# A change to a kernel

A Trainium2 kernel in Tile. Each change is traced through the code before it is run; then its result is given, and at the end why.

## The inputs

From the reference program:

~~~python
D_MODEL = 1024
BATCH = 1
SEQ = 1024
DEPTH = 1
DEC_BATCH = 1
DEC_SEQ = 32
PAST_LEN = 128
CHUNK = 64
N_PAST_CHUNKS = 8
ATT_HEADS = 8
ATT_HEAD_DIM = 64
ATT_WIDTH = ATT_HEADS * ATT_HEAD_DIM
MAX_REL = 256
REL_SIZE = MAX_REL + CHUNK
M_HEADS = 4
M_HEAD_DIM = 128
M_WIDTH = M_HEADS * M_HEAD_DIM
CONV_W = 4
D_FF = -(-8 * D_MODEL // (3 * 256)) * 256
IN_WIDTH = 3 * ATT_WIDTH + 4 * M_WIDTH + 2 * M_HEADS + 2 * D_MODEL
EPS = 1e-6
NEG = -1e30
kernel_name = 'hybrid_stream_bandattn_mlstm_step'
_drawn_inputs = setup_inputs
def setup_inputs(seed: int = 0) -> dict:
    key = jax.random.key(seed)
    ks = jax.random.split(key, 32)
    f32 = jnp.float32
    D = D_MODEL
    def nrm(k, shape, scale):
        return jax.random.normal(k, shape, f32) * scale
    pc = min(N_PAST_CHUNKS * CHUNK, PAST_LEN)
    b_if = jnp.concatenate([
        nrm(ks[14], (DEPTH, M_HEADS), 0.1),
        jnp.linspace(3.0, 6.0, M_HEADS, dtype=f32)[None, :] + nrm(ks[15], (DEPTH, M_HEADS), 0.1),
    ], axis=-1)
    return {
        'x_prompt': nrm(ks[0], (BATCH, SEQ, D), 1.0),
        'x_sample': nrm(ks[1], (DEC_BATCH, DEC_SEQ, D), 1.0),
        'cache_k': nrm(ks[2], (DEPTH, DEC_BATCH, pc, ATT_HEADS, ATT_HEAD_DIM), 1.0),
        'cache_v': nrm(ks[3], (DEPTH, DEC_BATCH, pc, ATT_HEADS, ATT_HEAD_DIM), 1.0),
        'state_conv': nrm(ks[4], (DEPTH, DEC_BATCH, CONV_W - 1, 2 * M_WIDTH), 1.0),
        'state_C': nrm(ks[5], (DEPTH, DEC_BATCH, M_HEADS, M_HEAD_DIM, M_HEAD_DIM), 1.0),
        'state_n': nrm(ks[6], (DEPTH, DEC_BATCH, M_HEADS, M_HEAD_DIM), 1.0),
        'state_m': nrm(ks[7], (DEPTH, DEC_BATCH, M_HEADS), 1.0),
        'c_prompt': nrm(ks[8], (BATCH, D), 1.0),
        'c_sample': nrm(ks[9], (DEC_BATCH, D), 1.0),
        'w_ada': nrm(ks[10], (DEPTH, D, 6 * D), 0.5 * D ** -0.5),
        'b_ada': nrm(ks[11], (DEPTH, 6 * D), 0.02),
        'g_mix': 1.0 + nrm(ks[12], (DEPTH, D), 0.02),
        'w_in': nrm(ks[13], (DEPTH, D, IN_WIDTH), D ** -0.5),
        'b_if': b_if,
        'conv_w': nrm(ks[16], (DEPTH, CONV_W, 2 * M_WIDTH), CONV_W ** -0.5),
        'conv_b': nrm(ks[17], (DEPTH, 2 * M_WIDTH), 0.02),
        'rel_bias': nrm(ks[18], (DEPTH, ATT_HEADS, REL_SIZE), 0.5),
        'mh_gain': 1.0 + nrm(ks[19], (DEPTH, M_WIDTH), 0.02),
        'w_br_att': nrm(ks[20], (DEPTH, ATT_WIDTH, D), ATT_WIDTH ** -0.5),
        'w_br_mlstm': nrm(ks[21], (DEPTH, M_WIDTH, D), M_WIDTH ** -0.5),
        'w_out': nrm(ks[22], (DEPTH, D, D), D ** -0.5),
        'g_ffn': 1.0 + nrm(ks[23], (DEPTH, D), 0.02),
        'w_gate_up': nrm(ks[24], (DEPTH, D, 2 * D_FF), D ** -0.5),
        'w_down': nrm(ks[25], (DEPTH, D_FF, D), D_FF ** -0.5),
        'g_final': 1.0 + nrm(ks[26], (D,), 0.02),
    }
def setup_inputs(seed=0):
    import zlib
    import numpy as np
    out = dict(_drawn_inputs(seed))
    spreads = {}
    factors = {'cache_k': 3.1, 'rel_bias': 4.908, 'mh_gain': 28.668, 'g_ffn': 8.0, 'g_final': 7.47}
    for name, (base, spread) in spreads.items():
        noise = np.random.default_rng([zlib.crc32(name.encode()), seed]).standard_normal(out[name].shape)
        drawn = base * np.exp(spread * noise) if base else spread * noise
        out[name] = jnp.asarray(drawn.astype(out[name].dtype))
    for name, factor in factors.items():
        out[name] = (out[name] * factor).astype(out[name].dtype)
    return out
~~~

## The kernel

This version passes the check below. Parts that the changes do not touch are left out, as marked.

~~~python
from contextlib import ExitStack
import concourse.bass as bass
import concourse.tile as tile
from concourse import mybir
from concourse.masks import make_identity
from concourse._compat import with_exitstack
F32 = mybir.dt.float32
F32R = mybir.dt.float32r
BF16 = mybir.dt.bfloat16
AF = mybir.ActivationFunctionType
ALU = mybir.AluOpType
ENG = mybir.EngineType
PSUM = bass.MemoryType.PSUM
DRAM = bass.MemoryType.DRAM
P = 128
# ... lines 16 to 21 left out
KD = D // P
H = 8
DH = 64
# ... lines 25 to 33 left out
QA, KA, VA, QM, KM, VM, OM, GT, GA, GM = 0, 512, 1024, 1536, 2048, 2560, 3072, 3584, 3592, 4616
R_ADA, R_GMIX, R_GFFN, R_GAIN, R_CW, R_CB, R_C = 0, 48, 56, 64, 68, 100, 108
PASSES = ((0, 0), (1, 0), (0, 1))
ROWS = ((slice(0, DH), slice(DH, P)), (slice(DH, P), slice(0, DH)))
def col_segments(lo, hi):
    out = []
    if lo < S:
        out.append((0, lo, min(hi, S)))
    if hi > S:
        out.append((1, max(lo, S), hi))
    return out
class Weights:
    def __init__(self):
        self.blocks = []
        self.loaded = self.split_n = self.done = 0
        self.ahead = 2
        self.hold = None
    def add(self, block):
        self.blocks.append(block)
    def advance(self):
# ... lines 54 to 57 left out
        while True:
            room = self.split_n < min(n, self.done + self.ahead) and self.split_n < self.loaded - (self.loaded < n)
            if room and blocks[self.split_n] is self.hold:
# ... lines 61 to 65 left out
            elif self.loaded < min(n, self.split_n + 3):
                x = blocks[self.loaded]
                x[3] = x[0]()
                self.loaded += 1
            else:
                return
    def load(self, n):
        while self.loaded < n:
            x = self.blocks[self.loaded]
            x[3] = x[0]()
            self.loaded += 1
    def use(self, w):
        self.advance()
        assert any(w is x for x in self.blocks[self.done:self.split_n])
# ... lines 80 to 82 left out
class Side:
# ... lines 84 to 86 left out
    def start(self, gen, steps, ticks, delay=0):
        job = [gen, steps / ticks, -delay * steps / ticks]
        self.jobs.append(job)
# ... lines 90 to 111 left out
def hybrid_stream_step(
# ... lines 113 to 115 left out
    c_prompt, c_sample, w_ada, b_ada, g_mix, w_in, b_if, conv_w, conv_b, rel_row,
# ... lines 117 to 120 left out
):
    nc = tc.nc
    dbg = dbg or {}
    pe, act, dve, pool, sp = nc.tensor, nc.scalar, nc.vector, nc.gpsimd, nc.sync
    xp, xs_in = x_prompt[0], x_sample[0]
    w_in, w_ada, w_out, w_down = w_in[0], w_ada[0], w_out[0], w_down[0]
    w_bra, w_brm, w_gu = w_br_att[0], w_br_mlstm[0], w_gate_up[0]
    cp = ctx.enter_context(tc.tile_pool(name="const", bufs=1))
    slots = ctx.enter_context(tc.tile_pool(name="slots", bufs=16))
    wraw = ctx.enter_context(tc.tile_pool(name="wraw", bufs=3))
# ... lines 131 to 140 left out
    def nm(s):
        uid[0] += 1
        return f"{s}_{uid[0]}"
    def slot(shape, dt=F32):
        return slots.tile(shape, dt, tag="s", name=nm("s"))
    def tmpt(shape=(P, T), dt=F32):
        return tmp.tile(list(shape), dt, tag="t", name=nm("t"))
    def mmt():
        return mm.tile([P, 512], F32, tag="mm", name=nm("mm"))
    def ps_s():
        return ps.tile([P, 1024], F32, tag="S", name=nm("psS"))
    def ps_t():
        return ps.tile([P, 1024], F32, tag="PT", name=nm("psT"))
    def ps_v():
        return ps.tile([P, 512], F32, tag="pv", name=nm("psV"))
    def f(ap):
        return ap.bitcast(F32)
    side = Side()
    W = Weights()
    ident = cp.tile([P, P], F32, name="ident")
    make_identity(nc, ident)
    ones = cp.tile([P, 2], F32, name="ones")
    pool.memset(ones, 1.0)
    rows2 = cp.tile([P, 2], F32, name="rows2")
    pool.memset(rows2, 0.0)
    pool.memset(rows2[:DH, 0:1], 1.0)
    pool.memset(rows2[DH:, 1:2], 1.0)
# ... lines 168 to 174 left out
            act.dma_start(prow[row:row + src.shape[-1] // P], src.rearrange("o (r c) -> (o r) c", c=P))
        act.dma_start(prow[R_CW:R_CW + 32], conv_w.rearrange("o j (r c) -> (o j r) c", c=P))
    for i in range(KD):
        if i % 2 == 0:
            xt = slot([P, 2, D])
            xtok += [xt[:, 0], xt[:, 1]]
        sp.dma_start(xtok[i], xp[i * P:(i + 1) * P])
        if i == 3:
            param_loads()
    xsm = tmpt((TS, D))
    sp.dma_start(xsm, xs_in)
    NR = R_C + 16
    cols = cp.tile([P, NR], F32, name="cols")
    csil = cp.tile([P, KD, 2], F32, name="csil")
    cmix = cp.tile([P, 2, KD], F32, name="cmix")
    def param_cols():
        pt = ps_v()
        pe.transpose(pt[:, :NR], prow[:NR], ident[:NR, :NR])
        dve.tensor_copy(cols, pt[:, :NR])
        act.activation(csil, cols[:, R_C:R_C + 16].rearrange("p (c k) -> p k c", c=2), AF.Silu)
        for c in range(2):
            pool.tensor_copy(cmix[:DH, c], csil[:DH, :, c])
            pool.tensor_copy(cmix[DH:, c], csil[DH:, :, 1 - c])
    def bc2(ap):
        return ap.unsqueeze(1).to_broadcast([P, 2, KD])
    def bcast_cols(dst, col, widths, base):
        at, i = base, 0
        while i < len(widths):
            pt = mmt()
            o, start = 0, at
            while i < len(widths) and o + widths[i] <= 512:
                n = widths[i]
                pe.matmul(pt[:, o:o + n], col[:n, i:i + 1].to_broadcast([n, P]), ident[:n, :n],
                          start=True, stop=True)
                o += n
                i += 1
            act.activation(dst[:, start:start + o], pt[:, :o], AF.Copy)
            at += o
    ssq = cp.tile([P, NB], F32, name="ssq")
    pool.memset(ssq, 1.0)
    rstd = cp.tile([P, NB], F32, name="rstd")
    xres = dr.tile([KD, P, T], F32, name="xres")
    xTs, xns = [], []
    for j in range(KD):
        if j % 2 == 0:
# ... lines 220 to 231 stand in the diff
        junk = tmpt((P, D), BF16)
        dve.tensor_tensor_reduce(junk[:n], src, src, 1.0, 0.0, ALU.mult, ALU.add, ssq[:n, i:i + 1])
    def x_transposes(g, j):
        pt = mmt()
        for i in range(4):
            pe.transpose(pt[:, i * P:(i + 1) * P], xtok[g * 4 + i][:, j * P:(j + 1) * P], ident)
        act.activation(xTs[j][:, g * 512:(g + 1) * 512], pt, AF.Copy)
    for g in range(2):
        for i in range(4):
            square_sum(g * 4 + i)
        for j in range(KD):
            if g == 1 and j == 2:
                param_cols()
            x_transposes(g, j)
    square_sum(8)
    for j0 in range(0, KD, 4):
        pt = mmt()
        for j in range(j0, j0 + 4):
            pe.transpose(pt[:, (j - j0) * TS:(j - j0 + 1) * TS], xsm[:, j * P:(j + 1) * P], ident[:TS, :TS])
        for j in range(j0, j0 + 4):
            act.activation(xTs[j][:, S:T], pt[:, (j - j0) * TS:(j - j0 + 1) * TS], AF.Copy)
# ... lines 253 to 268 stand in the diff
                if k == 0:
                    dve.tensor_scalar(acv[c], was[k][:, :NV * P], csil[:, k, c:c + 1], None, op0=ALU.mult)
                else:
                    dve.scalar_tensor_tensor(acv[c], was[k][:, :NV * P], csil[:, k, c:c + 1], acv[c],
# ... lines 273 to 288 stand in the diff
        if i:
            dve.scalar_tensor_tensor(s1, s1, 1.0, bc2(cols[:, R_GMIX:R_GMIX + 8]), op0=ALU.add, op1=ALU.mult)
    hs = []
    def scaled_x(j, lo=0, hi=T):
        if j % 2 == 0 and lo == 0:
# ... lines 294 to 310 stand in the diff
            scaled_x(j + 1) if j + 1 < KD else None
            low_h(j)
            return
# ... lines 314 to 322 stand in the diff
    def wsplit_tile():
        return wsp.tile([P, 2, 4, P], F32R, tag="wsp", name=nm("wsp"))
    def split_to(dst, src, eng=dve):
        act.activation(dst[:, 0], src, AF.Copy)
        eng.tensor_tensor(dst[:, 1], src, f(dst[:, 0]), op=ALU.subtract)
    def weight(parts, nk, uses=3, home=None):
        def load():
            raw = wraw.tile([P, KD, P], F32, tag="wraw", name=nm("wraw"))
            k = 0
            for src in parts:
                n = src.shape[0] // P
                sp.dma_start(raw[:, k:k + n], src.rearrange("(k p) c -> p k c", p=P))
                k += n
            return raw
        def split(raw):
            if home is slots:
                t = slot([P, 2, KD, P], F32R)
                wt = [t[:, :, :4], t[:, :, 4:]]
            else:
                wt = [wsplit_tile() for _ in range(0, nk, 4)]
            for i, t in enumerate(wt):
                n = min(4, nk - 4 * i)
                split_to(t[:, :, :n], raw[:, 4 * i:4 * i + n], pool if (W.done or home is slots) and not hm_n[1] else dve)
            return wt
        return [load, split, uses, None, 0 if home is slots else -(-nk // 4)]
    def unit(w, w0, xt, lo, hi, last=True):
        wt = W.use(w)
        pt = mmt()
        n = len(xt)
        for k in range(n):
            for q, (a, b) in enumerate(PASSES):
                pe.matmul(pt[:, :hi - lo], wt[(w0 + k) // 4][:, a, (w0 + k) % 4], xt[k][:, b, lo:hi],
                          start=(k == 0 and q == 0), stop=(k == n - 1 and q == 2))
            if k % 2 == 0 and k:
                side.flush(1)
            if k % 2 == 1:
                side.tick()
        if last:
# ... lines 361 to 371 stand in the diff
        W.split_n = 2
    def first_units(ws):
        for k in range(KD):
            first_h(k)
            if k == 0:
                S, PT = ps_s(), ps_t()
# ... lines 378 to 383 stand in the diff
                W.advance()
# ... lines 385 to 393 stand in the diff
        for w, pt in zip(ws, pts):
            first[id(w)] = [p[:, :hi - lo] for p, (lo, hi) in zip(pt, TILES)]
            for _ in TILES:
                W.used(w)
    def units(w):
        done = first.get(id(w))
        for t, (lo, hi) in enumerate(TILES):
            yield lo, hi, done[t] if done else unit(w, 0, hs, lo, hi)
    gp_cm = tc.tile_pool(name="gates", bufs=1)
    gp = gp_cm.__enter__()
    att_cm = tc.tile_pool(name="att", bufs=2)
    ap_ = att_cm.__enter__()
    ya_d = dr.tile([4, P, T], F32, name="ya_d")
    rb_d = dr.tile([H, P, FLEN], F32, name="rb_d")
    g_d = dr.tile([16, P, T], F32, name="g_d")
    m_d = dr.tile([NC, P], F32, name="m_d")
    def w_cols(c0, home=None):
        return weight([w_in[:, c0:c0 + P]], KD, 3, home)
    plan = []
    att_q, att_k, att_v, vst_t, kf_t, vf_t = {}, {}, {}, {}, {}, {}
    def k_block(hp):
        w = w_cols(KA + hp * P)
        def run():
            kt = att_k[hp] = slot([P, 2, T], F32R)
            kf = ap_.tile([P, T - 512], F32, tag="kf", name=nm("kf"), bufs=1)
            for lo, hi, pt in units(w):
                for hh, (u, v) in enumerate(ROWS):
                    act.activation(kt[u, hh, lo:hi], pt[u], AF.Copy)
                a = max(lo, 512)
                if a < hi:
                    act.activation(kf[:, a - 512:hi - 512], pt[:, a - lo:], AF.Copy)
                for hh, (u, v) in enumerate(ROWS):
                    dve.tensor_tensor(kt[v, hh, lo:hi], pt[u], f(kt[u, hh, lo:hi]), op=ALU.subtract)
            W.advance()
            side.later += [lambda: None, lambda: k_tail(hp, kf), lambda: sample_tail(kf[:, 512:], new_k_s, hp)]
        run.w = w
        return run
    def k_tail(hp, kf):
        pt = mmt()
        for i in range(4):
            pe.transpose(pt[:, i * P:(i + 1) * P], kf[:, i * P:(i + 1) * P], ident)
        put_tokens(pt, new_k_p, hp)
    def sample_tail(src, out, hp):
        pt = mmt()
        pe.transpose(pt[:TS, :P], src, ident)
        stg = ap_.tile([P, 4, P], F32, tag="stg", name=nm("stg"), bufs=2)
        dve.tensor_copy(stg[:TS, 0], pt[:TS, :P])
        sp.dma_start(out[0, 0].rearrange("t h d -> t (h d)")[:, hp * P:(hp + 1) * P], stg[:TS, 0])
        return stg[:TS, 0]
    def put_tokens(pt, out, hp):
        stg = ap_.tile([P, 4, P], F32, tag="stg", name=nm("stg"), bufs=2)
        act.activation(stg, pt.rearrange("p (i c) -> p i c", i=4), AF.Copy)
        act.dma_start(out[0, 0].rearrange("(i p) h d -> p i (h d)", p=P)[:, :, hp * P:(hp + 1) * P], stg)
    def v_block(hp):
        w = w_cols(VA + hp * P)
        def run():
# ... lines 450 to 454 left out
            W.advance()
            side.later += [lambda: v_tail(hp, vf, 0), lambda: None, lambda: v_tail(hp, vf, 1), lambda: None,
                           lambda: v_sample(hp, vf)]
            if hp == 0:
                side.later.append(lambda: cache_kv(ckv))
        run.w = w
        return run
    def split_heads(dst, src, eng=None):
        hi, lo = (dst[:, :, :, 0], dst[:, :, :, 1]) if len(dst.shape) == 5 else (dst[:, :, 0], dst[:, :, 1])
        if eng is None:
# ... lines 465 to 467 left out
        dve.tensor_tensor(lo, src, f(hi), op=ALU.subtract)
    def v_tail(hp, vf, g):
        if g == 0:
            att_v[hp] = slot([P, KD, 2, 2, DH], F32R)
# ... lines 472 to 478 left out
    def v_sample(hp, vf):
        vst = vst_t[hp] = ap_.tile([TS, 2, 2, DH], F32R, tag="vst", name=nm("vst"))
        stg = sample_tail(vf[:, S:T], new_v_s, hp)
        split_heads(vst, stg.rearrange("p (h d) -> p h d", h=2), dve)
    def low_queries(hp, lo, hi):
        for hh, (u, v) in enumerate(ROWS):
            dve.tensor_tensor(q_low[0][u, hh, lo:hi], q_raw[hp][u, lo:hi], f(att_q[hp][u, hh, lo:hi]), op=ALU.subtract)
    def q_block(hp):
        w = w_cols(QA + hp * P, None if hp else slots)
        def run():
            qt = att_q[hp] = slot([P, 2, T], F32R)
            raw = q_raw[hp] = tmpt()
            if hp == 0:
# ... lines 492 to 495 left out
                q_low.append(ql)
            for lo, hi in TILES:
                pt = unit(w, 0, hs, lo, hi)
                act.activation(raw[:, lo:hi], pt, AF.Copy, scale=DH ** -0.5)
                for hh, (u, v) in enumerate(ROWS):
                    act.activation(qt[u, hh, lo:hi], pt[u], AF.Copy, scale=DH ** -0.5)
# ... lines 502 to 507 left out
    def gate_block(g, j):
        w = w_cols((GA, GM)[g] + j * P)
        def run():
            raw = tmpt()
            for lo, hi in TILES:
                pt = unit(w, 0, hs, lo, hi)
                act.activation(raw[:, lo:hi], pt, AF.Copy)
            sp.dma_start(g_d[2 * j + g], raw)
# ... lines 516 to 526 left out
    def cache_kv(ckv):
        t = slot([P, 2, 2, 512], F32R)
        cv = t[:, 0].rearrange("p s c -> p (s c)").rearrange("p (h s d) -> p h s d", s=2, d=DH)
# ... lines 530 to 536 left out
        for hh, (u, v) in enumerate(ROWS):
            dve.tensor_tensor(ck[v, hh], pt4[u], f(ck[u, hh]), op=ALU.subtract)
        split_heads(cv, ckv[:, 1].rearrange("p (h d) -> p h d", d=DH), dve)
        ckv_t.extend([ck, cv])
    def rel_bias_tile(h):
        bt = ap_.tile([P, WIN], F32, tag="bias", name=nm("bias"))
# ... lines 543 to 547 left out
    def attention(hp):
# ... lines 549 to 557 left out
        def scores(it):
# ... lines 559 to 562 left out
            sc = ps_s()
            st = ap_.tile([P, WIN], F32, tag="st", name=nm("st"), bufs=3)
            mx = ap_.tile([P, 4], F32, tag="mx", name=nm("mx"), bufs=4)
# ... lines 566 to 586 left out
            act.activation(st[:n, :w], st[:n, :w], AF.Exp, bias=mx[:n, 1:2], scale=-1.0, accum_out=mx[:n, 2:3])
# ... lines 588 to 591 left out
        def transposed(st, n, w):
            pT = ps_t()
            pv = ap_.tile([P, 2, WIN], F32R, tag="pT", name=nm("pT"))
# ... lines 595 to 605 left out
        def low_part(pT, pv, cuts):
            for m, a, b in cuts:
                dve.tensor_tensor(pv[:m, 1, a:b], pT[:m, a:b], f(pv[:m, 0, a:b]), op=ALU.subtract)
        def values(it, pv, w):
            hh, qi = it
            hd = slice(hh * DH, (hh + 1) * DH)
            if qi % 2 == 0:
                yps[0] = ps_v()
# ... lines 614 to 626 left out
            if qi % 2 == 1 or qi == 8:
                q4 = yp[:, :i * 2 * c].rearrange("p (i s c) -> p i s c", i=i, s=2)
                y = yaT[hd, a:a + i * c].rearrange("p (i c) -> p i c", i=i)
                act.activation(y, q4[DH:, :, 0], AF.Copy)
                dve.tensor_tensor(y, q4[:DH, :, 0], y, op=ALU.add)
                dve.tensor_tensor(y, q4[:DH, :, 1], y, op=ALU.add)
# ... lines 633 to 683 left out
    def vm_block(pr):
        wd = 256 + (8 if pr == 0 else 0)
        def load():
            raw = slot([P, KD, 264])
            sp.dma_start(raw[:, :, :256],
                         w_in[:, VM + pr * 256:VM + (pr + 1) * 256].rearrange("(k p) c -> p k c", p=P))
            if pr == 0:
                sp.dma_start(raw[:, :, 256:264], w_in[:, GT:GT + 8].rearrange("(k p) c -> p k c", p=P))
            return raw
        def split(raw):
            wh, wl = slot([P, KD, 264], F32R), slot([P, KD, 264], F32R)
            def piece(k):
                h, r = wh[:, k:k + 2, :wd], raw[:, k:k + 2, :wd]
                act.activation(h, r, AF.Copy)
                pool.tensor_tensor(wl[:, k:k + 2, :wd], r, f(h), op=ALU.subtract)
            side.later += [lambda k=k: piece(k) for k in range(0, KD, 2)]
            return wh, wl
        w = [load, split, NB, None, 0]
        def run():
# ... lines 703 to 705 left out
            for i in range(NB):
                whl = W.use(w)
                n = P if i < 8 else TS
                pt = mmt()
                for k in range(KD):
                    for q, (a, b) in enumerate(PASSES):
                        pe.matmul(pt[:n, :wd], hs[k][:, a, i * P:i * P + n], whl[b][:, k, :wd],
# ... lines 713 to 717 left out
                W.used(w)
# ... lines 719 to 722 left out
            W.advance()
            if pr == 0:
                gate_jobs.append(side.start(gate_math(), 1, 1))
# ... lines 726 to 730 left out
    def gate_math():
# ... lines 732 to 751 left out
        dve.scalar_tensor_tensor(lf, fx, 0.0, acc, op0=ALU.min, op1=ALU.subtract)
# ... lines 753 to 763 left out
        dve.tensor_tensor(cs, GT9[:, :, 0:4], bcs, op=ALU.subtract)
# ... lines 765 to 804 left out
        pe.matmul(pt[:NC, 0:1], mrow[:, 3], ones[:1, 0:1], start=True, stop=True)
# ... lines 806 to 810 left out
        act.activation(WI, M, AF.Exp, bias=mcol[:, 0:1], scale=-1.0)
# ... lines 812 to 814 left out
        act.activation(WS, cT, AF.Exp, bias=mcol[:, 1:2])
# ... lines 816 to 825 left out
        pe.matmul(pt[:, 3 * NC:4 * NC], WI[:, P - 1:P].to_broadcast([NC, P]), ident[:NC, :NC],
                  start=True, stop=True)
        dve.tensor_copy(wc, pt[:, :4 * NC].rearrange("p (a c) -> p a c", a=4))
    def conv_block(b):
        w = w_cols(QM + b * P)
        def run():
            h = b % MH
            if qk[h] is None:
# ... lines 834 to 837 left out
            for lo, hi in TILES:
                pt = unit(w, 0, hs, lo, hi)
                for c, x, y in col_segments(lo, hi):
                    act.activation(xin[:, x + 3 + 3 * c:y + 3 + 3 * c], pt[:, x - lo:y - lo], AF.Copy)
            W.advance()
            conv_jobs.append(side.start(conv_tail(b, xin, qk[h][:, b // 4]), 4, 10))
# ... lines 844 to 846 left out
    def conv_tail(b, xin, dst):
        cuts = ((dst[:, 0:S], 0, S), (dst[:, S:T], S + 3, TS))
        for o, x0, n in cuts:
            act.activation(o, xin[:, x0:x0 + n], AF.Identity, bias=cols[:, R_CB + b:R_CB + b + 1],
# ... lines 851 to 864 left out
    def mlstm(pr):
# ... lines 866 to 869 left out
        C = mp.tile([P, 2, P + 1], F32, tag="C", name=nm("C"), bufs=3)
        pool.memset(C, 0.0)
        st = {"C": C}
        Cs = mp.tile([P, 2, P + 1], F32, tag="Cs", name=nm("Cs"))
# ... lines 874 to 884 left out
        def first(i):
            n = P if i < 8 else TS
            t0 = i * P
            mb = mp.tile([P, 2, P], F32, tag="mb", name=nm("mb"), bufs=3)
# ... lines 889 to 891 left out
            pa = ps_s()
# ... lines 893 to 896 left out
            Wt = mp.tile([P, 2, P], F32, tag="W", name=nm("W"), bufs=3)
            for hh in range(2):
                r = r0 + hh
                dve.scalar_tensor_tensor(Wt[:n, hh, :n], mb[:n, hh, :n], gw[:n, 5, r:r + 1], maskbig[:n, :n],
                                         op0=ALU.subtract, op1=ALU.max)
            act.activation(Wt[:n, :, :n], Wt[:n, :, :n], AF.Exp, scale=-1.0)
            kw = mp.tile([P, 2, P], F32, tag="kw", name=nm("kw"))
# ... lines 904 to 911 left out
        def second(i, Wt, kw, n, t0):
# ... lines 913 to 918 left out
            pn, pc = ps_t(), ps_v()
# ... lines 920 to 926 left out
            num = mp.tile([P, 2, P + 1], F32, tag="num", name=nm("num"), bufs=4)
# ... lines 928 to 931 left out
            Cn = mp.tile([P, 2, P + 1], F32, tag="C", name=nm("C"), bufs=3)
# ... lines 933 to 938 left out
            dn = mp.tile([P, 4, 2], F32, tag="dn", name=nm("dn"), bufs=3)
# ... lines 940 to 943 left out
            sq = mp.tile([P, P], F32, tag="sq", name=nm("sq"))
# ... lines 945 to 962 left out
        for i in range(NB + 3):
# ... lines 964 to 974 left out
            if 0 <= i - 1 < NB:
                _, Wt, kw, n, t0 = a.pop(i - 1)
# ... lines 977 to 982 left out
    def ada_tile():
        return gp.tile([P, 512], F32, tag="wa", name=nm("wa"), bufs=2)
# ... lines 985 to 990 left out
    def ada_rest():
        for ch in range(8):
# ... lines 993 to 1005 left out
            pool.tensor_scalar(swapped[:DH], ac[DH:, 1], 1.0, 1.0, op0=ALU.mult, op1=ALU.mult)
            pool.tensor_scalar(swapped[DH:], ac[:DH, 1], 1.0, 1.0, op0=ALU.mult, op1=ALU.mult)
# ... lines 1008 to 1015 left out
            dve.tensor_tensor(amod2[:, ch // 2, :, (ch % 2) * 4:(ch % 2 + 1) * 4],
                              pt[:, :8].rearrange("p (k c) -> p c k", c=2),
                              cols[:, r0:r0 + 4].unsqueeze(1).to_broadcast([P, 2, 4]), op=ALU.add)
# ... lines 1019 to 1024 left out
    def om_block(b):
        w = w_cols(OM + b * P)
        def run():
            if b % 2 == 0:
                om[b // 2] = slot([P, 2, T])
            for lo, hi in TILES:
                pt = unit(w, 0, hs, lo, hi)
# ... lines 1032 to 1034 left out
    def branch_operands():
        for b in range(4):
# ... lines 1037 to 1042 left out
            ym.append(y)
# ... lines 1044 to 1047 left out
        for b in range(4):
            raw = tmpt()
            sp.dma_start(raw, ya_d[b])
            y = slot([P, 2, T], F32R)
            split_to(y, raw)
            ya.append(y)
# ... lines 1054 to 1063 left out
    def mix(a, b):
        out = []
        for i, x in enumerate(a):
            out.append(x)
            out += b[i * len(b) // len(a):(i + 1) * len(b) // len(a)]
        return out
    def open_mls():
        att_cm.__exit__(None, None, None)
        mls_cm = tc.tile_pool(name="mls", bufs=2)
        mp_t.append(mls_cm.__enter__())
        mp_t.append(mls_cm)
# ... lines 1075 to 1095 left out
    for _, blocks, _, _ in segs:
        for run in blocks:
            W.add(run.w)
    class Seven:
        def __init__(self, src):
            self.s = {}
            raw = {}
            def load(c):
                raw[c] = wraw.tile([P, KD, P], F32, tag="wraw", name=nm("wraw"))
                sp.dma_start(raw[c], src(c).rearrange("(k p) c -> p k c", p=P))
            def a(i, j):
                return raw[i][:, 4 * j:4 * j + 4]
            def sums(*names):
                if "s3" in names:
                    self.tiles = tmpt((P, 2, 4, P)), tmpt((P, 2, 4, P))
                    for i, n in enumerate(("s3", "s2", "s1", "s4")):
                        self.s[n] = self.tiles[i // 2][:, i % 2]
                x = self.s
                for n in names:
                    u, v, op = {"s1": lambda: (a(1, 0), a(1, 1), ALU.add),
                                "s2": lambda: (x["s1"], a(0, 0), ALU.subtract),
                                "s3": lambda: (a(0, 0), a(1, 0), ALU.subtract),
                                "s4": lambda: (a(0, 1), x["s2"], ALU.subtract)}[n]()
                    dve.tensor_tensor(x[n], u, v, op=op)
            def block(src, names=(), ld=lambda: None):
                def split(_):
# ... lines 1122 to 1126 left out
            self.blocks = [
                block(lambda: a(0, 0), ld=lambda: load(0)),
                block(lambda: a(0, 1), ("s3", "s1"), lambda: load(1)),
                block(lambda: self.s["s1"], ("s2",)),
# ... lines 1131 to 1136 left out
    class Fifteen:
        FORMS = (8, 12, 14, 11, 9, 3, 6, 2, 5, 13, 1, 10, 0, 4, 7)
        def __init__(self, rows, eng):
            self.rows, self.raw, self.eng = rows, {}, eng
            plus, minus = ALU.add, ALU.subtract
# ... lines 1142 to 1161 left out
        def load(self, i):
            if i == 3:
                self.raw[i] = hk_pool[0].tile([P, 4, P], F32, tag="spare", name=nm("spare"))
                return
            if i == 2 and hk_pool:
                raw = hk_pool[0].tile([P, KD, P], F32, tag="raw", name=nm("raw"))
            else:
                raw = wraw.tile([P, KD, P], F32, tag="wraw", name=nm("wraw"))
            self.raw[i] = raw
            sp.dma_start(raw, self.rows[i].rearrange("(k p) c -> p k c", p=P))
        def block(self, dst, x=None, op=None, y=None, loads=()):
            def a(ij):
                return self.raw[ij[0]][:, 4 * ij[1]:4 * ij[1] + 4]
            def ld():
                for i in loads:
                    if i < 3:
                        self.load(i)
            def make():
                if 3 in loads:
                    self.load(3)
                if op is not None:
                    self.eng.tensor_tensor(a(dst), a(x), a(y), op=op)
            n = len(self.sums)
            self.sums.append(make)
            def split(_):
# ... lines 1187 to 1192 left out
    def last_blocks(src):
        raw = []
        def load():
            raw.append(wraw.tile([P, KD, P], F32, tag="wraw", name=nm("wraw")))
            sp.dma_start(raw[0], src.rearrange("(k p) c -> p k c", p=P))
        def split(i):
            t = wsplit_tile()
            a = [raw[0][:, 4 * n:4 * n + 4] for n in range(2)]
            if i == 2:
                pool.tensor_tensor(a[1], a[1], a[0], op=ALU.subtract)
            split_to(t, a[min(i, 1)])
            return [t]
        return [[load if i == 0 else lambda: None, lambda _, i=i: split(i), 2, None, 1] for i in range(3)]
    def gate_up(c, fb):
        return w_gu[:, c * DFF + fb * P:c * DFF + (fb + 1) * P]
    w_merge = [weight([w_bra[:, j * P:(j + 1) * P], w_brm[:, j * P:(j + 1) * P]], KD) for j in range(KD)]
    parts = [TILES[:1], TILES[1:]]
    w_o = [[weight([w_out[:, j * P:(j + 1) * P]], KD, len(p)) for j in range(KD)] for p in parts]
    NPLAIN = 3
    w_f = [[weight([gate_up(c, fb)], KD, 3, slots if fb == 1 else None)
            for c in range(2)] for fb in range(NPLAIN)]
    hk_rows = [gate_up(c, fb) for fb in range(NPLAIN, NF - 1) for c in range(2)]
    fifteen = [Fifteen(hk_rows[i:i + 3], dve if i < 3 else pool) for i in range(0, len(hk_rows), 3)]
    w_last = [last_blocks(gate_up(c, NF - 1)) for c in range(2)]
    def down(k0, k1, j):
        return w_down[k0 * P:k1 * P, j * P:(j + 1) * P]
    NSEVEN = 2
    KP = NF - NSEVEN * KD
    w_d0 = [weight([down(0, KP, j)], KP, 1) for j in range(KD)]
    seven_d = [[Seven(lambda c, g=g, j=j: down(KP + g * KD, KP + (g + 1) * KD, j + 4 * c)) for j in range(4)]
               for g in range(NSEVEN)]
    chunks = [(k, min(k + KD, NF)) for k in range(0, NF, KD)]
    w_d1 = [[weight([down(a, b, j)], b - a, 1) for a, b in chunks] for j in range(KD)]
    for w in w_merge + w_o[0] + w_o[1] + [w for ws in w_f for w in ws]:
        W.add(w)
    for x in fifteen:
        for w in x.blocks:
            W.add(w)
    for w in w_last[0] + w_last[1] + w_d0:
        W.add(w)
    prev = None
    for x in seven_d[0] + seven_d[1]:
        for i, w in enumerate(x.blocks[:6]):
            W.add(w)
            if i == 3 and prev:
                W.add(prev.blocks[6])
        prev = x
    W.add(prev.blocks[6])
# ... lines 1241 to 1246 stand in the diff
    for j in range(KD):
        sp.dma_start(xres[j], xTs[j])
    first_units([run.w for run in segs[0][1][:2]])
    W.ahead = 2
    for i, (before, blocks, gen, steps) in enumerate(segs):
        before()
        job = None
        if i == 1:
            ada = side.start(ada_rest(), ADA_STEPS, 495)
        if gen is not None:
            ticks = sum(4 * run.w[2] for run in blocks)
            delay = 13 if i >= 5 else 0
            job = side.start(gen(), steps, ticks - delay - 4, delay)
        for run in blocks:
            run()
        if job:
            side.drain(job)
    side.drain(ada)
    side.flush()
    mp_t[1].__exit__(None, None, None)
    gp_cm.__exit__(None, None, None)
    x2p = ctx.enter_context(tc.tile_pool(name="x2p", bufs=1))
    def x2_tile(dt=F32):
        return x2p.tile([P, 2, T], dt, tag="x2", name=nm("x2"), bufs=4)
    xq = [x2_tile() for _ in range(4)]
    x2 = [xq[j % 4][:, j // 4] for j in range(KD)]
    sl_pool = []
    def open_sl():
        cm = tc.tile_pool(name="sl", bufs=7)
        sl_pool[:] = [cm.__enter__(), cm]
    def close_sl():
        sl_pool[1].__exit__(None, None, None)
    open_sl()
    merged = []
    for j in range(KD):
        ga, gm = tmpt(), tmpt()
        sp.dma_start(ga, g_d[2 * j])
        sp.dma_start(gm, g_d[2 * j + 1])
        sp.dma_start(x2[j], xres[j])
        mg = slot([P, 2, T], F32R)
        for lo, hi in TILES:
            act.activation(gm[:, lo:hi], gm[:, lo:hi], AF.Sigmoid)
            act.activation(ga[:, lo:hi], ga[:, lo:hi], AF.Sigmoid)
            pm = unit(w_merge[j], 4, ym, lo, hi, False)
            dve.tensor_tensor(gm[:, lo:hi], pm, gm[:, lo:hi], op=ALU.mult)
# ... lines 1292 to 1295 left out
        merged.append(mg)
# ... lines 1297 to 1299 left out
    def third_tile():
        return sl_pool[0].tile([P, NT], F32, tag="sl", name=nm("sl"))
    def statistics(lo, hi):
        subs = [(a, min(a + P, hi)) for a in range(lo, hi, P)]
        pt = ps_v()
        rs = sl_pool[0].tile([P, 2, 4], F32, tag="rs", name=nm("rs"), bufs=2)
        dve.memset(rs[:, 0], 1.0)
        sq = sq_last[lo]
        for i, (a, b) in enumerate(subs):
            pe.matmul(pt[:b - a, i:i + 1], ss[:, a:b], ones[:, 0:1], start=True, stop=False)
            pe.matmul(pt[:b - a, i:i + 1], sq[:, a - lo:b - lo], ones[:, 0:1], start=False, stop=True)
# ... lines 1311 to 1316 left out
    def second_norm(tiles):
        todo, known = [], {}
        for i, (lo, hi) in enumerate(tiles):
            if i == 0:
                yield
                known[lo] = statistics(lo, hi)
                for _ in range(5):
# ... lines 1324 to 1327 left out
            for j in range(KD):
                if len(h2) <= j:
                    h2.append(slot([P, 2, T], F32R))
                for c, a, b in col_segments(lo, hi):
                    hv = x2[j][:, a:b]
                    dve.scalar_tensor_tensor(hv, hv, s2[:, c, j:j + 1], rb2[:, a:b], op0=ALU.mult, op1=ALU.mult)
                    act.activation(h2[j][:, 0, a:b], hv, AF.Identity, bias=sh2[:, c, j:j + 1])
                if todo:
                    low(*todo.pop())
                todo.append((j, lo, hi))
# ... lines 1338 to 1344 left out
    def low(j, lo, hi):
        for c, a, b in col_segments(lo, hi):
            hv = x2[j][:, a:b]
            dve.scalar_tensor_tensor(h2[j][:, 1, a:b], hv, sh2[:, c, j:j + 1], f(h2[j][:, 0, a:b]),
                                     op0=ALU.add, op1=ALU.subtract)
            act.activation(hv, hv, AF.Identity, bias=sh2[:, c, j:j + 1])
# ... lines 1351 to 1353 left out
    FORMS = [[None] * 4 for _ in range(15)]
# ... lines 1355 to 1357 left out
    def pipelined(items):
        last = []
        for sums, dst, src in items:
            for eng, o, x, op, y in sums:
                eng.tensor_tensor(o, x, y, op=op)
            last.append((dst, src))
            yield from parts_of(last)
        for _ in range(2):
            last.append((None, None))
            yield from parts_of(last)
    def parts_of(last):
        if last[-2:-1] and last[-2][0] is not None:
            dst, src = last[-2]
            act.activation(dst[:, 0], src, AF.Copy)
        if last[-3:-2] and last[-3][0] is not None:
            dst, src = last[-3]
            dve.tensor_tensor(dst[:, 1], src, f(dst[:, 0]), op=ALU.subtract)
# ... lines 1375 to 1377 left out
    def early_forms():
        plus, minus = ALU.add, ALU.subtract
        def add(o, x, op, y):
            return (dve, o, x, op, y)
        def form(r, p, i, *sums):
            while i >= len(room) or room[i] is None:
# ... lines 1384 to 1417 left out
    def late_forms():
        free = list(spots)
        items = []
        for p in range(4):
            for r, src in zip(LATE, late[p]):
# ... lines 1423 to 1428 left out
                items.append(([], FORMS[r][p], src))
# ... lines 1430 to 1465 left out
    W.ahead = 4
# ... lines 1467 to 1474 left out
    for fb in range(2, NPLAIN):
        at = tmpt()
        for t in (TILES[1], TILES[2], TILES[0]):
            if fb == NPLAIN - 1 and t is TILES[0]:
# ... lines 1479 to 1488 left out
    hk_pool.append(hk_cm.__enter__())
    turn = [0]
    def bank(n=NT):
        i = turn[0] % 8
        t = pb.tile([P, 512], F32, tag=f"b{i}", name=nm("psb")) if i < 5 else mmt()
        turn[0] += 1
        return t[:, :n]
    def times(w, x, acc, start=True, stop=True, onto=False):
        wt, = W.use(w)
        for k in range(4):
            for q, (a, b) in enumerate(PASSES):
                pe.matmul(acc, wt[:, a, k], x[k][:, b], start=(start and not onto and k == 0 and q == 0),
                          stop=(stop and k == 3 and q == 2), skip_group_check=onto)
        W.used(w)
# ... lines 1503 to 1510 left out
    def fifteen_products(x, rows, done, beside):
        first = set()
        left = [(i, n) for ps in PARTS.values() for i, n, _ in ps]
        banks = {}
        for w, r in zip(x.blocks, x.FORMS):
# ... lines 1516 to 1522 left out
            for i, n, sign in PARTS[r]:
# ... lines 1524 to 1530 left out
                else:
                    dve.tensor_tensor(c, c, y, op=ALU.add if sign > 0 else ALU.subtract)
                left.remove((i, n))
                if (i, n) not in left:
                    complete.append((i, n))
            run_put_off()
            put_off.extend(lambda z=z: done(*z) for z in complete)
    def hk_row():
        return hk_pool[0].tile([P, T], F32, tag="row", name=nm("row"))
# ... lines 1540 to 1543 left out
    class Act:
        def __init__(self, fb, y):
            self.fb, self.y, self.rows, self.done = fb, y, {}, []
        def complete(self, c, x, n):
# ... lines 1548 to 1550 left out
            self.done.append(n)
# ... lines 1552 to 1556 left out
    def late_steps(r):
        if r == LATE[0]:
            side.drain(job)
        for _ in range(2):
            if job in side.jobs:
                side.step(job)
    for i in range(0, len(fifteen), 2):
# ... lines 1564 to 1566 left out
        def run(x, rows):
            fifteen_products(x, [y for _, _, y in rows], lambda i, n: rows[i][0].complete(*rows[i][1:], n), late_steps)
# ... lines 1569 to 1576 left out
    xq = [x2_tile() for _ in range(4)]
# ... lines 1578 to 1586 left out
    operands = [{n: [None] * 4 for n in NAMES} for _ in range(NSEVEN)]
    piece_of = {}
    def split_step(after, src, place, key):
# ... lines 1590 to 1593 left out
        steps.append((max(need, after), 1, run))
        return x
    def plan_group(g, fetch_at, sums_at, work_at, behind=()):
        def block(p, i):
            return x2[p][:, thirds[i]]
        def fetch(p):
            src = a_d[KP + g * KD + p][:, :cut]
            steps.append((fetch_at, 0, lambda: sp.dma_start(x2[p][:, :cut], src)))
        def subtract(dst, x, y, at=work_at):
            steps.append((at, 1, lambda: dve.tensor_tensor(block(*dst), block(*x), block(*y), op=ALU.subtract)))
        for p in range(KD):
            fetch(p)
        for p in range(4):
            subtract((p, 2), (p, 1), (p, 0), sums_at)
            subtract((p, 1), (p + 4, 1), (p, 1), sums_at)
        steps.extend(behind)
        freed = [split_step(work_at, block(p, 0), operands[g]["B11"], p) for p in range(4)]
        for p in range(4):
            subtract((p, 0), (p + 4, 1), (p, 2))
            subtract((p + 4, 2), (p + 4, 0), (p, 0))
        for n, (dp, i) in zip(NAMES[1:], ((4, 0), (0, 2), (0, 0), (4, 1), (0, 1), (4, 2))):
            freed += [split_step(work_at, block(p + dp, i), operands[g][n], p) for p in range(4)]
        free.extend((FIRST + 28 * g + (21, 22, 23, 24, 26, 27, 32)[i // 4], x) for i, x in enumerate(freed))
    def fetch_step(after, dst, src):
        steps.append((after, 0, lambda: sp.dma_start(dst, src)))
    def plan():
        for k in range(KP):
            fetch_step(0, x2[k][:, :cut], a_d[k][:, :cut])
        for k in range(KP):
            for i in range(2):
                free.append((FIRST, split_step(4, x2[k][:, thirds[i]], piece_of, (k, i))))
        plan_group(0, 9, BEFORE + 2, BEFORE + 2)
        behind = []
        while steps[-1][0] >= FIRST:
            behind.insert(0, steps.pop())
# ... lines 1629 to 1631 left out
        def fetch(k):
# ... lines 1633 to 1635 left out
            steps.append((at, 0, run))
        def split(k):
# ... lines 1638 to 1641 left out
            steps.append((max(need, at + (2 if k < 14 else 28)), 1, run))
# ... lines 1643 to 1658 left out
    for c in range(2):
# ... lines 1660 to 1666 left out
        outs.append(acc)
# ... lines 1668 to 1672 left out
        outs.append(acc)
# ... lines 1674 to 1679 left out
        dve.tensor_tensor(last, last, y, op=ALU.subtract)
        outs.append(last)
        for t, o in zip(thirds, outs):
# ... lines 1683 to 1688 left out
    for _ in range(3):
        t = slot([P, 3, cut])
        cs += [t[:, i] for i in range(3)]
    for j in range(KD):
        wt = W.use(w_d0[j])
# ... lines 1694 to 1704 left out
        W.used(w_d0[j])
    def seven_down(x, g, c1, c2, prev):
        b, o = iter(x.blocks), operands[g]
        c11, c12, c21, c22 = (c[:, thirds[i]] for c in (c1, c2) for i in range(2))
        def product(name, acc=None):
            acc = times(next(b), o[name], bank() if acc is None else acc, onto=acc is not None)
# ... lines 1711 to 1732 left out
    class Finish:
        def __init__(self, a, b):
            self.a, self.b, self.py = a, b, (bank(512), bank(512))
            self.st = sl_pool[0].tile([P, 4], F32, tag="fst", name=nm("fst"), bufs=4)
            self.y = tmpt((P, D))
            self.parts = 0
        def take(self, j0, j1):
            n = self.b - self.a
            for h in range(2):
                a, b = max(j0, 4 * h), min(j1, 4 * h + 4)
                if a >= b:
                    continue
# ... lines 1745 to 1765 left out
    class End:
        def __init__(self):
            self.cuts = [(a, min(a + P, T)) for a in range(cut, T, P)]
            self.py = [(bank(512), bank(512)) for _ in self.cuts]
            self.st = sl_pool[0].tile([P, 4, 3], F32, tag="est", name=nm("est"), bufs=1)
            pool.memset(self.st, 1.0)
            self.ys = [tmpt((P, D)) for _ in self.cuts]
# ... lines 1773 to 1780 left out
        def ahead(self):
# ... lines 1782 to 1786 left out
            for y, py, (a, b) in zip(self.ys, self.py, self.cuts):
                dve.tensor_tensor(y[:b - a, :512], py[0][:b - a], gB[:b - a, :512], op=ALU.mult)
        def last(self):
# ... lines 1790 to 1794 left out
            for i, (y, py, (a, b)) in enumerate(zip(self.ys, self.py, self.cuts)):
# ... lines 1796 to 1820 left out
    for j in range(KD):
# ... lines 1822 to 1825 left out
        for w, (k0, k1) in zip(w_d1[j], chunks):
            wt = W.use(w)
# ... lines 1828 to 1835 left out
            W.used(w)
# ... lines 1837 to 1847 left out
_INS = ["x_prompt", "x_sample", "cache_k", "cache_v", "state_conv", "state_C", "state_n", "state_m",
        "c_prompt", "c_sample", "w_ada", "b_ada", "g_mix", "w_in", "b_if", "conv_w", "conv_b", "rel_bias",
        "mh_gain", "w_br_att", "w_br_mlstm", "w_out", "g_ffn", "w_gate_up", "w_down", "g_final"]
_KV = (1, 1, 512, H, DH)
_OUTS = [(1, S, D), (1, TS, D), _KV, _KV, (1, 1, 3, D), (1, 1, MH, P, P), (1, 1, MH, P), (1, 1, MH),
         (1, 1, TS, H, DH), (1, 1, TS, H, DH), (1, 1, 3, D), (1, 1, MH, P, P), (1, 1, MH, P), (1, 1, MH)]
def kernel(**inputs):
# ... lines 1855 to 1861 left out
    for name in _INS:
# ... lines 1863 to 1867 left out
        args.append(nc.dram_tensor(f"in_{name}_dram", a.shape, _mybir.dt.from_np(a.dtype), kind="ExternalInput").ap())
    for i, shape in enumerate(_OUTS):
        args.append(nc.dram_tensor(f"out_{i}_dram", shape, F32, kind="ExternalOutput").ap())
# ... lines 1871 to 1874 left out
~~~

## The check

Each version is built for the chip and then run in the instruction-level simulator with its race detector on. The run must end, and the outputs must be finite and agree with the reference within bounds. A version can fail by a data race, a semaphore race, a deadlock, NaN or inf, wrong values, a read of memory that it has not written, or a refusal by the build. The simulator fills memory that was never written with NaN and refuses most reads of bytes that still belong to an earlier tile. Tile gives a tile its slot at its first write; tiles of one tag take their slots in the order in which the code first writes them, while other ready work may be reordered; a deadlock over slots is found when the kernel is built. The race detector takes semaphore waits and drains, with what follows from them, as order. Queue order serves between TensorE's matmuls and transposes, except in the row-tile case below; on another engine it does not order a compute instruction's write after an earlier compute instruction's read, whatever the distance. It also counts as data races, when nothing orders them, two engines on one PSUM bank and 32-partition quadrant, reads included; two matmuls from different row tiles of one tiling mode into one bank and quadrant; and two Pool instructions in which different Q7 cores both read or both write the same 16 partitions, the cores being counted from each operand's start partition. A wait on an engine's compute instruction covers its earlier compute instructions. Most reads of SBUF or PSUM bytes last written under another tensor's name are refused, padding included.

## Change 1, to the kernel above

~~~diff
--- before.py
+++ after.py
@@ -220,12 +220,13 @@
             xT2 = slot([P, 2, T])
         xTs.append(xT2[:, j % 2])
     was = []
+    first_ws, first_cols = [], (KA, VA)
     def load_ada(n):
         while len(was) < n:
             wa = slot([P, 2048])
             sp.dma_start(wa, w_ada[len(was) * P:(len(was) + 1) * P, 0:2048])
             was.append(wa)
-    load_ada(5)
+    load_ada(KD)
     def square_sum(i):
         n = P if i < 8 else TS
         src = xtok[i] if i < 8 else xsm
@@ -253,16 +254,17 @@
     pool.tensor_scalar(ssq, ssq, 1.0 / D, EPS, op0=ALU.mult, op1=ALU.add)
     pool.tensor_tensor(rstd, ssq, mhalf[:, :NB], op=ALU.pow)
     RB = tmpt()
-    psA = [ps_s(), ps_t()]
+    psA = [ps_v(), ps_t()]
+    RW = (DH, P)
     NV = 7
     acv = [tmpt((P, NV * P)) for _ in range(2)]
     def first_ada():
-        load_ada(KD)
-        W.load(3)
+        first_load()
         for k in range(KD):
-            c = csil[:, k].unsqueeze(1).to_broadcast([P, DH, 2])
             for b in (*range(8, 16), *range(NV, 8)):
-                out = psA[b // 8][:, (b % 8) * P:(b % 8 + 1) * P]
+                n = RW[b // 8]
+                out = psA[b // 8][:, (b % 8) * n:(b % 8 + 1) * n]
+                c = csil[:, k].unsqueeze(1).to_broadcast([P, n // 2, 2])
                 pe.matmul(out.rearrange("p (r c) -> p r c", c=2), was[k][:, b * P:(b + 1) * P], c,
                           start=(k == 0 and b in (NV, 8, 12)), stop=(k == KD - 1), skip_group_check=True)
             for c in range(2):
@@ -273,16 +275,26 @@
                                              op0=ALU.mult, op1=ALU.add)
             if k == 0:
                 bcast_cols(RB, rstd, [P] * 8 + [TS], 0)
+    def first_load():
+        for _ in range(2):
+            first_ws.append(wraw.tile([P, KD, P], F32, tag="wraw", name=nm("wraw")))
+        for half in range(2):
+            for raw, c in zip(first_ws, first_cols):
+                sp.dma_start(raw[:, 4 * half:4 * half + 4], w_in[512 * half:512 * half + 512, c:c + P].rearrange(
+                    "(k p) c -> p k c", p=P))
+        W.loaded = 2
+        W.load(3)
     def row_sums(a, b):
         for b in range(a, b):
             for c in range(2):
-                pe.matmul(psA[0][:, b * P + c:b * P + c + 1], acv[c][:, b * P:(b + 1) * P], ones[:, 0:1],
-                          start=(b + c == 0), stop=True, skip_group_check=True)
+                out = psA[0][:, b * DH:(b + 1) * DH].rearrange("p (r c) -> p r c", c=2)[:, :, c]
+                pe.matmul(out, acv[c][:, b * P:(b + 1) * P], ones[:, 0:1].to_broadcast([P, DH // 2]),
+                          start=False, stop=True, skip_group_check=True)
     sh1 = cp.tile([P, 2, KD], F32, name="sh1")
     s1 = cp.tile([P, 2, KD], F32, name="s1")
     def first_mod(i, a=0, b=KD):
         x = (sh1, s1)[i][:, :, a:b]
-        p3 = psA[i].rearrange("p (b r) -> p r b", r=P)
+        p3 = psA[i].rearrange("p (b r) -> p r b", r=RW[i])
         o = R_ADA + 8 * i
         dve.tensor_tensor(x, p3[:, 0:2, a:b], cols[:, o + a:o + b].unsqueeze(1).to_broadcast([P, 2, b - a]),
                           op=ALU.add)
@@ -294,17 +306,24 @@
             xn2 = slot([P, 2, T])
             xns.extend([xn2[:, 0], xn2[:, 1]])
         for c, a, b in col_segments(lo, hi):
-            dve.scalar_tensor_tensor(xns[j][:, a:b], xTs[j][:, a:b], s1[:, c, j:j + 1], RB[:, a:b],
-                                     op0=ALU.mult, op1=ALU.mult)
+            x = xns[j][:, a:b]
+            if c == 0:
+                dve.scalar_tensor_tensor(x, xTs[j][:, a:b], s1[:, c, j:j + 1], RB[:, a:b], op0=ALU.mult, op1=ALU.mult)
+            else:
+                pool.tensor_tensor(x, xTs[j][:, a:b], RB[:, a:b], op=ALU.mult)
+                pool.tensor_scalar(x, x, s1[:, c, j:j + 1], sh1[:, c, j:j + 1], op0=ALU.mult, op1=ALU.add)
     def high_h(j, lo=0, hi=T):
         if lo == 0:
             hs.append(slot([P, 2, T], F32R))
         for c, a, b in col_segments(lo, hi):
-            act.activation(hs[j][:, 0, a:b], xns[j][:, a:b], AF.Identity, bias=sh1[:, c, j:j + 1])
+            act.activation(hs[j][:, 0, a:b], xns[j][:, a:b], AF.Identity, bias=sh1[:, c, j:j + 1] if c == 0 else 0.0)
     def low_h(j, lo=0, hi=T):
         for c, a, b in col_segments(lo, hi):
-            dve.scalar_tensor_tensor(hs[j][:, 1, a:b], xns[j][:, a:b], sh1[:, c, j:j + 1], f(hs[j][:, 0, a:b]),
-                                     op0=ALU.add, op1=ALU.subtract)
+            x, o, h = xns[j][:, a:b], hs[j][:, 1, a:b], f(hs[j][:, 0, a:b])
+            if c == 0:
+                dve.scalar_tensor_tensor(o, x, sh1[:, c, j:j + 1], h, op0=ALU.add, op1=ALU.subtract)
+            else:
+                pool.tensor_tensor(o, x, h, op=ALU.subtract)
     def first_h(j):
         if j:
             high_h(j)
@@ -314,9 +333,7 @@
         for lo, hi in TILES:
             scaled_x(0, lo, hi)
             high_h(0, lo, hi)
-        row_sums(2, NV)
-        first_split(0)
-        first_mod(0, 2)
+        row_sums(2, 5)
         for lo, hi in TILES:
             low_h(0, lo, hi)
         scaled_x(1)
@@ -361,11 +378,9 @@
             W.used(w)
         return pt[:, :hi - lo]
     first = {}
-    first_ws = []
     def first_split(half):
         for w in W.blocks[:2]:
             if half == 0:
-                first_ws.append(w[3])
                 w[3] = [wsplit_tile(), wsplit_tile()]
         for w, raw in zip(W.blocks, first_ws):
             split_to(w[3][half], raw[:, 4 * half:4 * half + 4])
@@ -378,6 +393,8 @@
                 pts = [[mmt() for _ in TILES], [S[:, :512], S[:, 512:], PT[:, :512]]]
                 wts = [w[3] for w in ws]
             if k == 1:
+                first_mod(0, 2)
+            if k == 2:
                 first_split(1)
                 W.ahead = 3
             if k == 6:
@@ -385,9 +402,14 @@
             order = [(i, q, t) for i in range(2) for q in PASSES for t in range(3)]
             if k == 0:
                 order.sort(key=lambda x: x[1][1])
+                order.insert(12, None)
             if k == KD - 1:
                 order.sort(key=lambda x: (x[0], x[2]))
-            for i, (a, b), t in order:
+            for x in order:
+                if x is None:
+                    row_sums(5, NV)
+                    continue
+                i, (a, b), t = x
                 lo, hi = TILES[t]
                 pe.matmul(pts[i][t][:, :hi - lo], wts[i][k // 4][:, a, k % 4], hs[k][:, b, lo:hi],
                           start=(k == 0 and a + b == 0), stop=(k == KD - 1 and b == 1))
@@ -1241,6 +1263,7 @@
     for w in [w for ws in w_d1 for w in ws]:
         W.add(w)
     first_ada()
+    first_split(0)
     row_sums(0, 2)
     first_mod(1)
     first_mod(0, 0, 2)
~~~

### Trace

1. The diff, hunk by hunk.
 - `load_ada(5)` becomes `load_ada(KD)`: eight `wa` tiles in tag "s". `first_ws` moves up, and `first_cols = (KA, VA)` is new.
 - `psA[0]` moves from tag "S" (1024 columns) to tag "pv" (512 columns, one bank). `RW = (64, 128)` sets the block widths.
 - `first_ada` uses width `n`; `first_load` fetches two "wraw" tiles in halves and sets `W.loaded`.
 - `row_sums` writes 32 strided columns per `c` with `start=False`. `first_mod` uses `r=RW[i]`.
 - `scaled_x`, `high_h` and `low_h`: for `c == 1` the work goes to Pool, and the shift moves into `scaled_x`.
 - `first_h(0)`: `row_sums(2, 5)` only; `first_split(0)` and `first_mod(0, 2)` are removed.
 - `first_split` no longer fills `first_ws`.
 - `first_units`: `first_mod(0, 2)` at k == 1, `first_split(1)` at k == 2, and `row_sums(5, NV)` after twelve matmuls of k == 0.
 - `first_split(0)` follows `first_ada()`.

2. Slots of tag "s", `bufs=16`. `xtok` takes 4 tiles of [P, 2, D] and `xT2` takes 4. `wa` now takes 8, so 16 in all. The next are `xns` and `hs`. `xtok` is last read by `square_sum` and `x_transposes`, which precede them in the code and wait on none of them, so slots come free. This closes.

3. PSUM geometry of `psA[0]`. Block b=7 gives `out = psA[0][:, 448:512]`, viewed as r=32, c=2, with `c` broadcast to [P, 32, 2]; the shapes agree. For b=8, n=128, columns 0:128, broadcast [P, 64, 2]. b=15 ends at column 1024 of `psA[1]`. All fit.

4. Do the flags still give right sums? At k=0, b=7 has start set and clears the bits of the one bank of `psA[0]`. `row_sums` comes after `first_ada` on the TensorE queue, with `start=False`. For b=0, c=0 it writes columns 0, 2, ..., 62, and c=1 writes 1, 3, ..., 63. The Trainium skill's PSUM page says that a strided output sets bits only on the columns it addresses, and that a matmul without `first_mm` overwrites where the bit is clear. Each column is written once, so each is an overwrite. b=6 ends at column 448, next to b=7's block. The sums are right.

5. `first_mod` indices: `psA[0]` as `p (b r) -> p r b`, r=64 gives b=8. `p3[:, 0:2, a:b]` reads columns 64b and 64b+1, that is c=0 and c=1. For i=1, r=128 over 1024 columns gives the same. Correct.

6. Could a slot cycle arise at `S, PT = ps_s(), ps_t()`? `psA[1]` is read last by `first_mod(1)`, before `first_units`. `psA[0]` now lives in "pv" and is not needed by S. Its earlier user of that tag, `param_cols`, is finished by its copies to `cols`. No cycle is seen here. VectorE reads against TensorE writes of `psA[0]`'s bank are between accesses of one tile, which Tile orders.

7. `first_load`: two tiles, halves of rows 512*half, each written in raw[:, 4*half:4*half+4]. `W.load(3)` then loads block 2 into the third "wraw" buffer. `first_split(0)` reads half 0 of each and runs after `first_ada`. That the first two blocks use columns KA and VA rests on `segs`, which is left out.

8. Pool operands: `x`, `xTs` and `RB` are SBUF float32 on partitions 0:128. The two pointer scalars are both float32 [P, 1]. Legal, with no PSUM operand. The second Pool instruction reads what the first wrote on the same partitions, so the cores keep to their own.

9. New read of `sh1`. The line is `pool.tensor_scalar(x, x, s1[:, c, j:j + 1], sh1[:, c, j:j + 1], op0=ALU.mult, op1=ALU.add)` in `scaled_x`. Formerly `scaled_x` read only `s1`. Who writes `sh1[:, 1, j]` before this read? `sh1` is a fresh tile of the const pool. Its only printed writer is `first_mod(0, a, b)`, which writes columns a to b.
 - `first_mod(0, 0, 2)` before `first_units` writes columns 0 and 1.
 - `first_mod(0, 2)` writes columns 2 to 7, now in `first_units` under `if k == 1:`.

10. The loop by hand. k=0: `first_h(0)` runs `scaled_x(0, lo, hi)` and reads column 0 (written). `scaled_x(1)` reads column 1 (written). k=1: the body begins with `first_h(k)`. `first_h(1)` runs `high_h(1)`, then `scaled_x(j + 1)`, that is `scaled_x(2)` with lo=0, hi=T. `col_segments(0, T)` yields (0, 0, S) and (1, S, T). The second segment takes the Pool branch and reads `sh1[:, 1, 2:3]`. Only after `first_h(1)` returns does the code reach `if k == 1: first_mod(0, 2)`.

11. Could scheduling put the write first? Tile traces the read before the write, so it records a write-after-read dependency: the VectorE write waits for the Pool read. The read therefore meets column 2 unwritten on every schedule. `s1` is whole, since `first_mod(1)` ran with a=0, b=8, so only the shift is missing. Before the change the shift was read in `high_h(2)` at k=2, and that order would have held at k == 1. The read moved one trip earlier, with the shift now in `scaled_x`.

12. Later trips: k=2 runs `scaled_x(3)` after `first_mod(0, 2)`, so columns 3 to 7 are written. k=7 runs no `scaled_x`. Only j=2, tokens S to T, is hit. The simulator holds NaN in bytes never written.

13. Remaining places. `high_h` with bias 0.0 for c=1 and `low_h` as `x - h` agree with the shift already in `x`. `first_split(1)` at k == 2 precedes the use of `wts[i][1]` at k=4. `order.insert(12, None)` is unpacked only after the test for None. All close.

14. Weighing: the certain fault is the read of `sh1[:, 1, 2]` in `scaled_x(2)` before any write, on every schedule. The read of unwritten memory is forecast as the first failure.

Verdict before the run: it reads memory that it has not written, or goes out of bounds (chance of passing: 4 in 100).

### Result

The version read memory that it had not written, or went out of bounds.

~~~text
RuntimeError: Attempt to read data for sbuf tensor sh1_290 (id: 45) accessed memory that's uninitialized
~~~

## Trying a fix

Steps 9 to 11 found this fault: the message's sh1_290 is the `sh1` tile, and `scaled_x(2)`, called inside `first_h(1)`, reads its columns for j=2 before `first_mod(0, 2)` writes them. That call must precede `first_h(1)` while still following `row_sums(5, NV)` of k == 0.

~~~diff
--- before.py
+++ after.py
@@ -388,4 +388,6 @@
     def first_units(ws):
         for k in range(KD):
+            if k == 1:
+                first_mod(0, 2)
             first_h(k)
             if k == 0:
@@ -393,6 +395,4 @@
                 pts = [[mmt() for _ in TILES], [S[:, :512], S[:, 512:], PT[:, :512]]]
                 wts = [w[3] for w in ws]
-            if k == 1:
-                first_mod(0, 2)
             if k == 2:
                 first_split(1)
~~~

Columns 2 to 7 of `sh1` are now written before `scaled_x(2)` reads one, and all of `row_sums` already precedes that write, so the sums in `psA[0]` are complete. No tile, slot or matmul is added, and the k == 0 matmuls need only columns 0 and 1. The remaining risk is a second fault hidden behind the abort, such as the moved PSUM tile or the Pool path, which weighs moderately. Chance of passing: 77 in 100.

The patched version passed the check.

The run confirms that the fault is cured and nothing further failed; the patched version was not run on a chip. The try's "reads its columns for j=2" is too wide: of what `first_mod(0, 2)` writes, only `sh1[:, 1, 2:3]` is read before it. The k == 0 matmuls read `hs[0]` and so need column 0 alone; column 1 is needed in that trip by `scaled_x(1)`. The change is kept, but the VectorE add now stands ahead of `first_h(1)` for all six columns. Another mend would write column 2 there and leave 3 to 7 at their old place.

## Why change 1 failed

In a version, every tile column that a VectorE or Pool compute instruction reads needs a write earlier in program order. This comes from the code's order and the check's statement on unwritten memory. Before the change `scaled_x` read `s1` but not `sh1`, and the shift for j=2 was first read one trip later, in `high_h(2)`. A chip would be harmed too: by the same order, Pool would add whatever bytes that column held to the sample tokens of block 2, a wrong shift (not run).

The trace in hindsight. The forecast was right, and steps 10 and 11 decided it; they hold. Step 1 is wrong on `high_h`: for `c == 1` it stays on ScalarE with a bias of 0.0, and only the work of `scaled_x` and `low_h` goes to Pool. The forecast does not rest on this. The placement at `k == 1` would have served the old reader.

Recounted: eight `wa`, four `xtok` and four `xT2` tiles make 16; block 7 lies at 448:512 of `psA[0]`; block 15 ends at column 1024 of `psA[1]`; columns 2 to 7 were written at `k == 1`, of which only column 2 was read before that.

Step 7 rested on `segs`, which is left out, and step 6 on tag users partly left out. The patched version keeps the "pv" bank, the strided `row_sums`, `first_load` and the Pool path, and its pass settles those doubts for this check.

To carry over. When an operand's use moves from a later stage into an earlier one of a software-pipelined loop, list the columns written before each trip's first new read, counting the call that runs one index ahead.
